# A change to a kernel

A Trainium2 kernel in Tile. Each change is traced through the code before it is run; then its result is given, and at the end why.

## The inputs

From the reference program:

~~~python
D_MODEL = 1024
BATCH = 1
SEQ = 512
DEPTH = 2
GRID_W = 64
CTX_LEN = 256
N_MIXERS = 3
EPS = 1e-6
POOL_WINDOWS = (2, 4, 8, 16)
POOL_GROUPS = 4
POOL_GW = D_MODEL // POOL_GROUPS
HEAD_DIM = 128
N_HEADS = D_MODEL // HEAD_DIM
N_KV_HEADS = N_HEADS // 2
QKV_WIDTH = (N_HEADS + 2 * N_KV_HEADS) * HEAD_DIM
ROPE_BASE = 10000.0
Q_BLOCK = 128
CHUNK = 128
GMLP_HALF = 2 * D_MODEL
GMLP_GROUPS = 8
GMLP_GW = GMLP_HALF // GMLP_GROUPS
D_FF = 4 * D_MODEL
kernel_name = "hybrid_pool_gqa_gmlp_dit_block"
_drawn_inputs = setup_inputs
def setup_inputs(seed: int = 0) -> dict:
    key = jax.random.key(seed)
    ks = jax.random.split(key, 24)
    f32 = jnp.float32
    D = D_MODEL
    nP, nA, nG = n_layers_of(0), n_layers_of(1), n_layers_of(2)
    def nrm(k, shape, s):
        return jax.random.normal(k, shape, f32) * s
    return {
        "x": nrm(ks[0], (BATCH, SEQ, D), 1.0),
        "c": nrm(ks[1], (BATCH, D), 1.0),
        "ctx": nrm(ks[2], (BATCH, CTX_LEN, D), 1.0),
        "c_ctx": nrm(ks[3], (D,), 1.0),
        "ada_w": nrm(ks[4], (DEPTH, D, 6 * D), 0.5 * D ** -0.5),
        "ada_b": nrm(ks[5], (DEPTH, 6 * D), 0.02),
        "norm_g": 1.0 + nrm(ks[6], (DEPTH, 2, D), 0.02),
        "mlp_w1": nrm(ks[7], (DEPTH, D, D_FF), D ** -0.5),
        "mlp_w2": nrm(ks[8], (DEPTH, D_FF, D), D_FF ** -0.5),
        "pool_w": nrm(ks[9], (nP, POOL_GROUPS, POOL_GW, POOL_GW), POOL_GW ** -0.5),
        "pool_scale": 1.0 + nrm(ks[10], (nP, D), 0.02),
        "attn_w_qkv": nrm(ks[11], (nA, D, QKV_WIDTH), D ** -0.5),
        "attn_w_o": nrm(ks[12], (nA, N_HEADS * HEAD_DIM, D), (N_HEADS * HEAD_DIM) ** -0.5),
        "attn_q_g": 1.0 + nrm(ks[13], (nA, HEAD_DIM), 0.02),
        "attn_k_g": 1.0 + nrm(ks[14], (nA, HEAD_DIM), 0.02),
        "gm_w_in": nrm(ks[15], (nG, D, 2 * GMLP_HALF), D ** -0.5),
        "gm_ln_g": 1.0 + nrm(ks[16], (nG, GMLP_HALF), 0.02),
        "gm_ln_b": nrm(ks[17], (nG, GMLP_HALF), 0.02),
        "gm_ws": nrm(ks[18], (nG, GMLP_GROUPS, CHUNK, CHUNK), CHUNK ** -0.5),
        "gm_bs": nrm(ks[19], (nG, GMLP_GROUPS, CHUNK), 0.02),
        "gm_w_out": nrm(ks[20], (nG, GMLP_HALF, D), GMLP_HALF ** -0.5),
        "final_g": 1.0 + nrm(ks[21], (D,), 0.02),
    }
def setup_inputs(seed=0):
    import zlib
    import numpy as np
    out = dict(_drawn_inputs(seed))
    spreads = {}
    factors = {'ctx': 5.938,
     'norm_g': 4.136,
     'pool_scale': 8.0,
     'attn_q_g': 26.809,
     'attn_k_g': 28.134,
     'final_g': 7.471}
    for name, (base, spread) in spreads.items():
        noise = np.random.default_rng([zlib.crc32(name.encode()), seed]).standard_normal(out[name].shape)
        drawn = base * np.exp(spread * noise) if base else spread * noise
        out[name] = __import__('jax').numpy.asarray(drawn.astype(out[name].dtype))
    for name, factor in factors.items():
        out[name] = (out[name] * factor).astype(out[name].dtype)
    return out
~~~

## The kernel

This version passes the check below. Parts that the changes do not touch are left out, as marked.

~~~python
import math
from contextlib import ExitStack
import concourse.bass as bass
import concourse.tile as tile
from concourse import mybir
from concourse._compat import with_exitstack
F32 = mybir.dt.float32
F32R = mybir.dt.float32r
AF = mybir.ActivationFunctionType
ALU = mybir.AluOpType
AX = mybir.AxisListType
P = 128
D = 1024
KT = D // P
SEQ = 512
CTX = 256
T = SEQ + CTX
FF = 4096
CH = 256
NCH = FF // CH
HD = 128
NH = 8
NKV = 4
EPS = 1e-6
WINDOWS = (2, 4, 8, 16)
PAD = 8
PADW = PAD + SEQ + PAD + CTX + PAD
LAT0 = PAD
CTX0 = PAD + SEQ + PAD
GRID_W = 64
PASSES = ((0, 0), (0, 1), (1, 0))
CG = 4
ADA_1 = (0, 2, 4, 5, 6, 1, 7, 3, 8, 9, 10, 11)
STRASSEN_FROM = (5, 4)
@with_exitstack
def dit_block_kernel(ctx: ExitStack, tc: tile.TileContext, xT, cols, adab, adaw, w1, w2, wqkv, wo,
                     poolw, gvec, rope, edge, eye, out):
    nc = tc.nc
    act, dve, pool, pe = nc.scalar, nc.vector, nc.gpsimd, nc.tensor
    def sb(stack, name, bufs):
        return stack.enter_context(tc.tile_pool(name=name, bufs=bufs))
    const = sb(ctx, "const", 1)
    big = sb(ctx, "big", 1)
    wp = sb(ctx, "wp", 4)
    ap_ = sb(ctx, "ap", 2)
    rp = sb(ctx, "rp", 2)
    sc = sb(ctx, "sc", 4)
    sm = sb(ctx, "sm", 4)
    mc = sb(ctx, "mc", 5)
    raws = sb(ctx, "raws", 2)
    mm, aux = (ctx.enter_context(tc.tile_pool(name=n, bufs=b, space=bass.MemoryType.PSUM))
               for n, b in (("mm", 2), ("aux", 4)))
    scope = ExitStack()
    praws = sb(scope, "praws", 7)
    pp = sb(scope, "pp", 1)
    accp, rbp = (sb(scope, "ss", 2), "ss"), (rp, "r")
    uid = [0]
    def new(p, shape, dt, tag, bufs=None):
        uid[0] += 1
        kw = {"bufs": bufs} if bufs else {}
        return p.tile(shape, dt, tag=tag, name=f"{tag}{uid[0]}", **kw)
    def ps_mm():
        return new(mm, [P, 1024], F32, "mm")
    def ps_aux():
        return new(aux, [P, 512], F32, "aux")
    def hilo(hi, lo, src, lo_eng=dve):
        act.activation(hi, src, AF.Copy)
        lo_eng.tensor_tensor(lo, src, hi.bitcast(F32), op=ALU.subtract)
    ident = const.tile([P, P], F32, tag="ident", name="ident")
    nc.sync.dma_start(ident, eye)
    pcol = const.tile([P, 8, KT], F32, tag="pcol", name="pcol")
    nc.sync.dma_start(pcol, cols)
    h_lat = big.tile([P, KT, SEQ], F32, tag="h_lat", name="h_lat")
    h_ctx = big.tile([P, KT, CTX], F32, tag="h_ctx", name="h_ctx")
    praw = (praws, [P, 1024], F32, "praw")
    ada_acc = ada_r = None
    early = []
    for k in range(0, KT, 2):
        nc.sync.dma_start(h_lat[:, k : k + 2], xT[:, k : k + 2, :SEQ])
        nc.sync.dma_start(h_ctx[:, k : k + 2], xT[:, k : k + 2, SEQ:])
        early.append(new(*praw))
        nc.sync.dma_start(early[-1], adaw[0, 2, k // 2])
    bcol = pp.tile([P, 2, 48], F32, tag="bcol", name="bcol")
    nc.sync.dma_start(bcol, adab)
    edges = pp.tile([P, 4, 2, PAD], F32, tag="edges", name="edges")
    nc.sync.dma_start(edges, edge)
    ones_r = const.tile([P, P], F32R, tag="ones", name="ones")
    one = new(sm, [P, P], F32, "dg", 2)
    dve.memset(one, 1.0)
    act.activation(ones_r, one, AF.Copy)
    ones = ones_r.bitcast(F32)
    neghalf = const.tile([P, 8], F32, tag="neghalf", name="neghalf")
    pool.memset(neghalf, -0.5)
    mod = [const.tile([P, 48, 2], F32, tag=f"mod{i}", name=f"mod{i}") for i in range(2)]
    dve.tensor_copy(mod[1], bcol[:, 1].unsqueeze(2).to_broadcast([P, 48, 2]))
    am = [[const.tile([P, KT, 2], F32, tag=f"am{i}{j}", name=f"am{i}{j}") for j in range(2)] for i in range(2)]
    gp = const.tile([P, KT, 2], F32, tag="gp", name="gp")
    s_f = const.tile([P, KT, 2], F32, tag="s_f", name="s_f")
    cc = pcol[:, 6:8, :].rearrange("p s k -> p k s")
    th = new(sm, [P, KT, 2], F32, "sm16", 2)
    act.activation(th, cc, AF.Tanh, scale=0.5)
    th2 = new(sm, [P, KT, 2], F32, "sm16", 2)
    dve.scalar_tensor_tensor(th2, th, 1.0, cc, op0=ALU.add, op1=ALU.mult)
    dve.tensor_scalar(s_f, th2, 0.5, None, op0=ALU.mult)
    s_w = new(pp, [P, KT, P // CG], F32, "s_w")
    dve.memset(s_w, 0.0)
    dve.tensor_copy(s_w[:, :, :2], s_f)
    def load_w(src, lo_eng=dve, ring=None, raw=None):
        t = new(wp, [P, 2, 1024], F32R, "w")
        if raw is None:
            raw = new(*(ring or (raws, [P, 1024], F32, "raw")))
            nc.sync.dma_start(raw, src)
        hilo(t[:, 0], t[:, 1], raw, lo_eng)
        return t
    def a_scale(i, j, k0, k1):
        ns = 1 if i and j else 2
        g = pcol[:, 2 * i + j, k0:k1].unsqueeze(2).to_broadcast([P, k1 - k0, ns])
        s = (1 + 3 * j) * 8
        dve.scalar_tensor_tensor(am[i][j][:, k0:k1, :ns], mod[i][:, s + k0 : s + k1, :ns], 1.0, g, op0=ALU.add, op1=ALU.mult)
    def ada_done(i, b):
        k0 = 4 * (b % 2)
        if b // 2 in (1, 4):
            a_scale(i, b // 2 // 3, k0, k0 + 4)
        if i == 0 and b // 2 == 2:
            g = pcol[:, 4, k0 : k0 + 4].unsqueeze(2).to_broadcast([P, 4, 2])
            dve.tensor_tensor(gp[:, k0 : k0 + 4], mod[0][:, 16 + k0 : 20 + k0], g, op=ALU.mult)
    def ada0_block(b):
        ps = ps_aux()
        for u in range(4):
            if early:
                t = early.pop(0)
            else:
                t = new(*praw)
                nc.sync.dma_start(t, adaw[0, b, u])
            for kk in range(2):
                kt = 2 * u + kk
                o = kt % CG * (P // CG)
                pe.matmul(ps[o : o + P // CG, :512], s_w[:, kt], t[:, kk * 512 : kk * 512 + 512],
                          start=kt < CG, stop=kt >= KT - CG)
        row = new(sc, [P, 512], F32, "sc")
        act.activation(row, ps[:, :512], AF.Copy)
        pt = ps_aux()
        for c in range(4):
            pe.transpose(pt[:, c * P : c * P + P], row[:, c * P : c * P + P], ident)
        tmp = new(sm, [P, 4, 2], F32, "sm8")
        sums = pt.rearrange("p (c j s) -> p c s j", c=4, j=CG)[:, :, :2]
        dve.tensor_reduce(tmp, sums, axis=AX.X, op=ALU.add)
        bias = bcol[:, 0, 4 * b : 4 * b + 4].unsqueeze(2).to_broadcast([P, 4, 2])
        dve.tensor_tensor(mod[0][:, 4 * b : 4 * b + 4], tmp, bias, op=ALU.add)
        ada_done(0, b)
    def ada1_block(b):
        streams = (0, 1) if b < 4 else (0,)
        acc = ada_acc
        for u in range(4):
            t = new(*praw)
            nc.sync.dma_start(t, adaw[1, b, u])
            for kk in range(2):
                w = t[:, kk * 512 : kk * 512 + 512]
                kt = 2 * u + kk
                for s in streams:
                    scal = s_f[:, kt, s : s + 1]
                    if kt == 0:
                        dve.tensor_scalar(acc[:, s], w, scal, None, op0=ALU.mult)
                    else:
                        dve.scalar_tensor_tensor(acc[:, s], w, scal, acc[:, s], op0=ALU.mult, op1=ALU.add)
        yield
        rows = []
        for s in streams:
            r = ada_r
            hilo(r[0], r[1], acc[:, s])
            ps = ps_aux()
            for x in range(2):
                pe.matmul(ps, ones_r, r[x], start=x == 0, stop=x == 1)
            row = new(sc, [1, 512], F32, "sc")
            act.activation(row, ps[:1], AF.Copy)
            rows.append(row)
        yield
        for s, row in zip(streams, rows):
            pt = ps_aux()
            for c in range(4):
                pe.transpose(pt[:, c : c + 1], row[:, c * P : c * P + P], ident[:1, :1])
            x = mod[1][:, 4 * b : 4 * b + 4, s]
            dve.tensor_tensor(x, pt[:, :4], x, op=ALU.add)
        ada_done(1, b)
    def hs(k0, k1, c0, n):
        if c0 < SEQ:
            return h_lat[:, k0:k1, c0 : c0 + n]
        return h_ctx[:, k0:k1, c0 - SEQ : c0 - SEQ + n]
    def new_m(name, ctx_too=True):
        parts = [[big.tile([P, KT, SEQ], F32R, tag=t, name=f"{name}_{t}") for t in ("m_hi", "m_lo")]]
        if ctx_too:
            parts.append([[mc.tile([P, 4, CTX], F32R, tag="mc", name=f"{name}_c{x}{i}") for i in range(2)] for x in range(2)])
        return parts
    def ms(m, x, k, c0, n):
        if c0 < SEQ:
            return m[0][x][:, k, c0 : c0 + n]
        k0, k = (k.start // 4, slice(k.start % 4, (k.stop - 1) % 4 + 1)) if isinstance(k, slice) else (k // 4, k % 4)
        return m[1][x][k0][:, k, c0 - SEQ : c0 - SEQ + n]
    def squares(acc, k, w, c0, n, place=None):
        if acc is None:
            acc = new(accp[0], [P, w, n], F32, accp[1]) if place is None else place
            act.activation(acc, hs(k, k + w, c0, n), AF.Square)
        else:
            sq = new(sc, [P, w, n], F32, "sc")
            act.activation(sq, hs(k, k + w, c0, n), AF.Square)
            dve.tensor_tensor(acc, acc, sq, op=ALU.add)
        return acc
    def all_squares(c0, n, place=None, k1=KT):
        acc, w = None, 512 // n if place is None else place.shape[1]
        for k in range(0, k1, w):
            acc = squares(acc, k, w, c0, n, place)
        return acc
    def spread_rstd(n, accs, bank=None):
        m = n // P
        ps, o = (ps_aux(), 256) if bank else (ps_mm(), 512)
        sums = [acc[:, j] for acc in accs for j in range(acc.shape[1])]
        for i in range(m):
            for j, x in enumerate(sums):
                pe.matmul(ps[:, i : i + 1], x[:, i * P : i * P + P], ones[:, :1], start=j == 0, stop=j == len(sums) - 1)
        var = new(sm, [P, m], F32, "sm8")
        dve.tensor_scalar(var, ps[:, :m], 1.0 / D, EPS, op0=ALU.mult, op1=ALU.add)
        rr = new(sm, [P, m], F32, "sm8")
        pool.tensor_tensor(rr, var, neghalf[:, :m], op=ALU.pow)
        for i in range(m):
            dg = new(sm, [P, P], F32, "dg", 2)
            dve.tensor_scalar(dg, ident, rr[:, i : i + 1], None, op0=ALU.mult)
            pe.matmul(ps[:, o + i * P : o + i * P + P], ones, dg, start=True, stop=True)
        return ps[:, o : o + n]
    def rstd(c0, n, acc=None, place=None, bank=None):
        ps = spread_rstd(n, [all_squares(c0, n) if acc is None else acc], bank)
        rb = new(rbp[0], [P, n], F32, rbp[1]) if place is None else place
        act.activation(rb, ps, AF.Copy)
        return rb
    def modulated(i, j, ranges, m, ctx_eng=dve):
        for k in range(0, KT, 2):
            for c0, n, rb in ranges:
                s = 0 if c0 < SEQ else 1
                w = 512 // n
                for k0 in range(k, k + 2, w):
                    t = new(sc, [P, w, n], F32, "sc")
                    (ctx_eng if s else dve).tensor_tensor(t, hs(k0, k0 + w, c0, n), rb.unsqueeze(1).to_broadcast([P, w, n]), op=ALU.mult)
                    for x in range(w):
                        a, b = am[i][j][:, k0 + x, s : s + 1], mod[i][:, 24 * j + k0 + x, s : s + 1]
                        if (k0 + x) % 2 == 0:
                            act.activation(t[:, x], t[:, x], AF.Identity, scale=a, bias=b)
                        else:
                            dve.tensor_scalar(t[:, x], t[:, x], a, b, op0=ALU.mult, op1=ALU.add)
                    hilo(ms(m, 0, slice(k0, k0 + w), c0, n), ms(m, 1, slice(k0, k0 + w), c0, n), t)
            yield
    def norm_steps(i, j, c0, n, m, acc=None, place=None, bank=None):
        rb = rstd(c0, n, acc, place, bank)
        yield
        yield from modulated(i, j, [(c0, n, rb)], m)
    def step(steps):
        while steps:
            try:
                next(steps[0])
                return
            except StopIteration:
                steps.pop(0)
    def run(*steps):
        steps = list(steps)
        while steps:
            step(steps)
    def add_gated(dt, ps, gate, c0, n):
        s = 0 if c0 < SEQ else 1
        h = hs(dt, dt + 1, c0, n)[:, 0]
        dve.scalar_tensor_tensor(h, ps, gate[:, dt, s : s + 1], h, op0=ALU.mult, op1=ALU.add)
    def blocks_of(ranges):
        for c0, n in ranges:
            while n > 0:
                k = min(n, 512 - c0 % 512)
                yield c0, k
                c0, n = c0 + k, n - k
    def m1_chunk(ws, outs, m, groups):
        n = max(c + n for rs in groups for c, n in rs)
        pss = []
        for _ in range(0, len(ws), 1024 // n):
            ps = ps_mm()
            pss.extend(ps[:, i * n : i * n + n] for i in range(1024 // n))
        for ranges in groups:
            for w, ps in zip(ws, pss):
                for k in range(KT):
                    for wx in range(2):
                        lhs = w[:, wx, k * P : k * P + P]
                        for ax in range(2 - wx):
                            for c0, cn in blocks_of(ranges):
                                pe.matmul(ps[:, c0 : c0 + cn], lhs, ms(m, ax, k, c0, cn),
                                          start=k + wx + ax == 0, stop=k == KT - 1 and wx == 1)
        for a, ps in zip(outs, pss):
            r = new(rp, [P, T], F32, "r")[:, :n]
            act.activation(r, ps, AF.Relu)
            hi = a[:, 0, :n]
            act.activation(hi, r, AF.Square)
            act.activation(r, r, AF.Square)
            dve.tensor_tensor(a[:, 1, :n], r, hi.bitcast(F32), op=ALU.subtract)
    def strassen_inputs(m, xs, tmp, cuts):
        def quarter(i, j):
            return [m[0][x][:, 4 * i : 4 * i + 4, 256 * j : 256 * j + 256] for x in range(2)]
        def total(dst, a, b, op):
            s, e = (new(tmp[0], [P, 4, 256], F32, tmp[1]) for _ in range(2))
            for o, x, eng in ((s, 0, dve), (e, 1, pool)):
                eng.tensor_tensor(o, a[x].bitcast(F32), b[x].bitcast(F32), op=op)
            dve.tensor_tensor(s, s, e, op=ALU.add)
            hilo(dst[0], dst[1], s)
        b11, b12, b21, b22 = (quarter(i, j) for i in range(2) for j in range(2))
        b7, b6, b1 = ([t[:, x] for x in range(2)] for t in xs)
        sums = ((b7, b21, b22, ALU.add), (b6, b11, b12, ALU.add), (b1, b11, b22, ALU.add),
                (b12, b12, b22, ALU.subtract), (b21, b21, b11, ALU.subtract))
        def steps(todo):
            for x in todo:
                total(*x)
                yield
        return (b22, b12, b21, b11, b7, b6, b1), [steps(sums[i:j]) for i, j in zip((0,) + cuts, cuts + (5,))]
    def m1_strassen(raw, inputs, a, op, m=None):
        op = op()
        a11, a12, a21, a22 = (raw[:, i, 512 * j : 512 * j + 512] for i in range(2) for j in range(2))
        ps, px, py = ps_mm(), ps_aux(), ps_aux()
        places = [ps[:, i * 256 : i * 256 + 256] for i in range(4)] + [px[:, :256], px[:, 256:], py[:, :256]]
        parts = [(a11, a12, ALU.add, -1), (a11, None, None, 1), (a22, None, None, 1), (a21, a22, ALU.add, -1),
                 (a12, a22, ALU.subtract, 1), (a21, a11, ALU.subtract, 1), (a11, a22, ALU.add, 1)]
        if m:
            parts += [(a12, None, None, 1), (a21, None, None, 1)]
        got = []
        for n, (x, y, how, sign) in enumerate(parts):
            w = op(n)
            got.append(w)
            if y is not None:
                t = new(sc, [P, 512], F32, "sc")
                pool.tensor_tensor(t, x, y, op=how)
                x = t
            if sign > 0:
                hilo(w[:, 0], w[:, 1], x, pool if n == 6 else dve)
            else:
                act.activation(w[:, 0], x, AF.Copy, scale=-1.0)
# ... lines 336 to 352 left out
        todo = [(c, c, 1, 5), (d, d, 0, 7)]
        if m:
            pc = ps_aux()
            for t, ws in enumerate(((got[1], got[7]), (got[8], got[2]))):
                for k in range(KT):
                    for wx in range(2):
                        for ax in range(2 - wx):
                            pe.matmul(pc[:, t * 256 : t * 256 + 256], ws[k // 4][:, wx, k % 4 * P : k % 4 * P + P],
                                      ms(m, ax, k, SEQ, CTX), start=k + wx + ax == 0, stop=k == KT - 1 and wx == 1)
            todo.append((new(sc, [P, 2, 256], F32, "sc"), pc.rearrange("p (q n) -> p q n", q=2), 2, 6))
        for r, src, o, stride in todo:
            hi, lo = (blocks[:, o + x : o + x + stride + 1 : stride] for x in (0, 3))
            act.activation(r, src, AF.Relu)
            act.activation(hi, r, AF.Square)
            act.activation(r, r, AF.Square)
            dve.tensor_tensor(lo, r, hi.bitcast(F32), op=ALU.subtract)
    beside = []
    def m2_chunk(ws, a, gate, ranges, side=None, start=(), at=6, each=None):
        blocks = list(blocks_of(ranges))
        for dt in range(KT):
            if dt in (4, 7):
                step(beside)
            if side is not None:
                if dt == at:
                    side.extend(start)
                step(side)
            if dt % 4 < 2:
                ps = ps_mm()
                places = [ps[:, c0 % SEQ + i * SEQ : c0 % SEQ + i * SEQ + n] for i, (c0, n) in enumerate(blocks)]
            else:
                places = [ps_aux()[:, :n] for _, n in blocks]
            for t in range(2):
                for wx in range(2):
                    lhs = ws[t][:, wx, dt * P : dt * P + P]
                    for ax in range(2 - wx):
                        for ps, (c0, n) in zip(places, blocks):
                            pe.matmul(ps, lhs, a[:, t, ax, c0 : c0 + n], start=t + wx + ax == 0,
                                      stop=t == 1 and wx == 1)
            for ps, (c0, n) in zip(places, blocks):
                add_gated(dt, ps, gate, c0, n)
            if each:
                each(dt)
    def mlp(i, m, total, last, first=None, between=None, ahead=None, strassen=None):
        gate = mod[i][:, 40:48]
        prev, acts, sides = None, [], []
        for c in range(NCH):
            w2s = ()
            if prev is not None and 5 <= c < NCH - 1:
                w2s = [load_w(w2[i, 2 * c - 2 + t]) for t in range(2)]
            if not acts:
                several = 2 if first and c == 0 else 1
                acts = [new(ap_, [P, 2, 2, T], F32R, "act") for _ in range(several)]
                if strassen and c > 1 and c >= strassen[0]:
                    raw = strassen[2]()
                    for t in range(2):
                        nc.sync.dma_start(raw[:, t], w1[i, 2 * c + t])
                    m1_strassen(raw, inputs, acts[0], strassen[3], m if total > SEQ else None)
                    ws = ()
                else:
                    ws = [load_w(w1[i, 2 * c + t]) for t in range(2 * several)]
                outs = [a[:, t] for a in acts for t in range(2)]
                if not ws:
                    pass
                elif several > 1:
                    m1_chunk(ws, outs, m, first)
                else:
                    for t in range(2):
                        m1_chunk(ws[t : t + 1], outs[t : t + 1], m, [[(0, total)]])
            a = acts.pop(0)
            if between:
                between(c)
            if c == NCH - 1:
                break
            if strassen and c == 1:
                strassen = strassen(m)
                inputs, sides = strassen[1]
            if prev is not None:
                side = [sides.pop(0)] if sides else []
                m2_chunk(w2s or [load_w(w2[i, 2 * c - 2 + t]) for t in range(2)], prev, gate, [(0, total)], side)
                run(*side)
            prev = a
        wa, wb = ([load_w(w2[i, 2 * c + t]) for t in range(2)] for c in (NCH - 2, NCH - 1))
        (rng, each, after), rest = last[0], last[1:]
        m2_chunk(wa, prev, gate, [rng])
        m2_chunk(wb, a, gate, [rng], each=each)
        side = []
        m2_chunk(wa, prev, gate, [(rest[0][0][0], sum(r[1] for r, _, _ in rest))], side, [after], 2)
        if ahead:
            ahead()
        after = ()
        for n, (rng, each, then) in enumerate(rest):
            m2_chunk(wb, a, gate, [rng], side, after, each=each)
            after = [then]
        run(*side)
        return after
    rbs = [rstd(0, SEQ), rstd(SEQ, CTX)]
    for b in (2, 3, 0, 1):
        ada0_block(b)
    rest = const.tile([P, KT, 2], F32, tag="rest", name="rest")
    for k in (0, 4):
        dve.tensor_tensor(rest[:, k : k + 4], mod[0][:, k : k + 4], mod[0][:, k : k + 4], op=ALU.subtract)
    pw = new(wp, [P, 2, 1024], F32, "w")
    nc.sync.dma_start(pw, poolw.rearrange("p (g n) -> p g n", g=2))
    for b in (4, 5):
        ada0_block(b)
    segs = ((0, 0, SEQ, LAT0), (1, SEQ, CTX, CTX0))
    accs = [None, None]
    for g in range(4):
        win = WINDOWS[g]
        if g < 2:
            buf = new(ap_, [P, 2, 2, PADW], F32, "act")
        else:
            buf = big.tile([P, 4096], F32, tag=("m_hi", "m_lo")[g - 2], name=f"pool{g}")
            buf = buf[:, : 4 * PADW].rearrange("p (i k n) -> p i k n", i=2, k=2)
        if g < 3:
            parts, engs = (slice(0, 2),), (dve,)
            ping = [new(pp, [P, 2, PADW], F32, "ping", 2) if g else buf[:, 1]]
        else:
            parts, engs = (slice(0, 1), slice(1, 2)), (dve, pool)
            ping = [new(mc, [P, 1, 1024], F32, "mc")[:, :, :PADW] for _ in range(2)]
        for z in (0, PAD + SEQ, PADW - PAD):
            pool.memset(buf[:, 0, :, z : z + PAD], 0.0)
        for kk in range(2):
            k = 2 * g + kk
            for s, c0, n, p0 in segs:
                dve.tensor_tensor(buf[:, 0, kk, p0 : p0 + n], hs(k, k + 1, c0, n)[:, 0], rbs[s], op=ALU.mult)
        places = [None] * 2
        for part, eng, pg in zip(parts, engs, ping):
            w = part.stop - part.start
            a = cur = buf[:, 0, part]
            free = [pg, buf[:, 1, part]]
            lo_, hi_ = 0, PADW
            for lv in range(g + 1):
                nxt = free[lv % 2]
                l, r = (1, 0) if lv == 0 else (2 ** (lv - 1), 2 ** (lv - 1))
                lo_, hi_ = lo_ + l, hi_ - r
                eng.tensor_tensor(nxt[:, :, lo_:hi_], cur[:, :, lo_ - l : hi_ - l], cur[:, :, lo_ + r : hi_ + r], op=ALU.add)
                cur = nxt
            for s, c0, n, p0 in segs:
                for e in range(2):
                    v = cur[:, :, p0 + e * (n - PAD) : p0 + e * (n - PAD) + PAD]
                    dve.tensor_tensor(v, v, edges[:, g, e].unsqueeze(1).to_broadcast([P, w, PAD]), op=ALU.mult)
            for s, c0, n, p0 in segs:
                v = cur[:, :, p0 : p0 + n]
                dve.scalar_tensor_tensor(v, v, 1.0 / win, a[:, :, p0 : p0 + n], op0=ALU.mult, op1=ALU.subtract)
                for kk in range(w):
                    k = 2 * g + part.start + kk
                    act.activation(v[:, kk], v[:, kk], AF.Identity, scale=am[0][0][:, k, s : s + 1], bias=rest[:, k, s : s + 1])
            for kk in range(w):
                places[part.start + kk] = cur[:, kk]
        for d in range(2):
            ps = ps_mm()
            for kc in range(2):
                o = (g % 2) * 512 + kc * 256 + d * P
                for s, c0, n, p0 in segs:
                    pe.matmul(ps[:, c0 : c0 + n], pw[:, g // 2, o : o + P], places[kc][:, p0 : p0 + n],
                              start=kc == 0, stop=kc == 1)
            for s, c0, n, p0 in segs:
                add_gated(2 * g + d, ps[:, c0 : c0 + n], gp, c0, n)
                accs[s] = squares(accs[s], 2 * g + d, 1, c0, n)
        if g in (1, 2):
            ada0_block((6, 8)[g - 1])
    rbs = [rstd(0, SEQ, accs[0]), rstd(SEQ, CTX, accs[1])]
    for b in (7, 9):
        ada0_block(b)
    m = new_m("m")
    run(modulated(0, 1, [(0, SEQ, rbs[0]), (SEQ, CTX, rbs[1])], m, pool))
    def between0(c):
        if c == 0:
            ada0_block(10)
            ada0_block(11)
        if 2 <= c < 14:
            beside.append(ada1_block(ADA_1[c - 2]))
            step(beside)
    parts = {}
    def lazy_m(name, ctx_too):
        if name not in parts:
            parts[name] = new_m(name, ctx_too)
        return parts[name]
    spot = {}
    def to_attn(c0, n):
        def place():
            if c0 not in spot:
                if c0 == SEQ:
                    spot[c0] = new(mc, [P, 2, 2, n], F32, "mc")
                else:
                    t = new(ap_, [P, 4, 2, n], F32, "act")
                    spot[0], spot[256] = t[:, :2], t[:, 2:]
            return spot[c0]
        def each(dt):
            if dt % 2:
                squares(place()[:, 0] if dt > 1 else None, dt - 1, 2, c0, n, place()[:, 0])
        def after():
            yield from norm_steps(1, 0, c0, n, lazy_m("a", True), place()[:, 0], place()[:, 1, 0])
        return (c0, n), each, after()
    last = [to_attn(SEQ, CTX), to_attn(0, 256), to_attn(256, 256)]
    kws = []
    def strassen0(m):
        nonlocal scope, praw, ada_acc, ada_r
        scope.close()
        scope = ExitStack()
        xsp, opp, rawp = sb(scope, "xs", 1), sb(scope, "op", 3), sb(scope, "pair", 1)
        xs = [xsp.tile([P, 2, 4, 256], F32R, tag=f"xs{i}", name=f"xs0{i}") for i in range(3)]
        praw = (raws, [P, 1024], F32, "raw")
        ada_acc = new(mc, [P, 2, 512], F32, "mc")
        ada_r = [xsp.tile([P, 512], F32R, tag=f"ada{x}", name=f"ada{x}") for x in range(2)]
        def op():
            got = {}
            def tile_of(n):
                for key, pair in (("a", (1, 2)), ("b", (7, 8))):
                    if n in pair:
                        if key not in got:
                            got[key] = new(wp, [P, 2, 2, 512], F32R, "w")
                        return got[key][:, n - pair[0]]
                return new(opp, [P, 2, 512], F32R, "op")
            return tile_of
        return STRASSEN_FROM[0], strassen_inputs(m, xs, (opp, "op"), (0, 1, 3)), lambda: new(rawp, [P, 2, 1024], F32, "pair"), op
    norm = mlp(0, m, T, last, between=between0, strassen=strassen0, ahead=lambda: kws.extend(load_w(wqkv[u], pool) for u in range(2)))
    am_ = lazy_m("a", True)
    scope.close()
    scope = ExitStack()
    kvp = sb(scope, "kvp", 1)
    accp = rbp = (mc, "mc")
    kk = kvp.tile([P, 2, NKV, T], F32R, tag="k", name="k")
    v = kvp.tile([P, 2, 6, NKV * HD], F32R, tag="v", name="v")
    tabs = big.tile([P, 4, 4, HD], F32, tag="h_ctx", name="tabs")
    scale = HD ** -0.5
    def project(ws, ps, width, tt):
        for k in range(KT):
            u, o = k * width // 1024, k * width % 1024
            for ax in range(2):
                lhs = ms(am_, ax, k, tt * P, P)
                for wx in range(2 - ax):
                    pe.matmul(ps, lhs, ws[u][:, wx, o : o + width], start=k + ax + wx == 0, stop=k == KT - 1 and ax == 1)
    def inv_rms(x, n):
        sq = new(sc, [P, n, HD], F32, "sc")
        act.activation(sq, x, AF.Square)
        ss = new(sm, [P, n], F32, "sm8")
        dve.tensor_reduce(ss, sq, axis=AX.X, op=ALU.add)
        dve.tensor_scalar(ss, ss, 1.0 / HD, EPS, op0=ALU.mult, op1=ALU.add)
        rr = new(sm, [P, n], F32, "rr", 4)
        pool.tensor_tensor(rr, ss, neghalf[:, :n], op=ALU.pow)
        return rr
    def rotated(ps, kind, t0, t, h):
        x = new(sc, [P, t, h, HD], F32, "sc")
        y = new(sc, [P, t, h, HD], F32, "sc")
        cos, sin = (tabs[:, 2 * kind + i, t0 : t0 + t] for i in range(2))
        p = ps.rearrange("p (t h c) -> p t h c", t=t, h=h)
        dve.tensor_tensor(x, p, cos.unsqueeze(2).to_broadcast([P, t, h, HD]), op=ALU.mult)
        for i, o in ((0, 64), (64, 0)):
            dve.tensor_tensor(y[:, :, :, i : i + 64], p[:, :, :, o : o + 64],
                              sin[:, :, i : i + 64].unsqueeze(2).to_broadcast([P, t, h, 64]), op=ALU.mult)
        dve.tensor_tensor(x, x, y, op=ALU.add)
        return x
    def k_tile(ws, tt):
        ps = ps_aux()
        project(ws, ps, NKV * HD, tt)
        yield
        ph = ps.rearrange("p (h c) -> p h c", h=NKV)
        rr = inv_rms(ph, NKV)
# ... lines 613 to 617 left out
        dve.tensor_tensor(x, x, rr.unsqueeze(2).to_broadcast([P, NKV, HD]), op=ALU.mult)
        yield
        pt = ps_aux()
# ... lines 621 to 624 left out
    def v_tile(ws, tt):
        ps = ps_aux()
        project(ws, ps, NKV * HD, tt)
        hilo(v[:, 0, tt], v[:, 1, tt], ps)
    def q_steps(ws, half, key):
        ps = ps_aux()
# ... lines 631 to 633 left out
        rr = inv_rms(ps.rearrange("p (n c) -> p n c", n=4), 4)
# ... lines 635 to 639 left out
        pt = ps_aux()
# ... lines 641 to 650 left out
        ps = ps_mm()
# ... lines 652 to 666 left out
    def turn(i, st):
        if i % 2 == 0:
            st["pT", i // 2] = new(ap_, [P, 2, 6, 256], F32R, "act")
        pT, pr, qq = st["pT", i // 2], st.pop(i), i % 2
        for b in range(2):
            pt = ps_aux()
            for k in range(3):
                o = (3 * b + k) * P
                pe.transpose(pt[:, k * P : k * P + P], pr[:, o : o + P], ident)
            hi, lo = (pT[:, x, 3 * b : 3 * b + 3, qq * P : qq * P + P] for x in range(2))
            hilo(hi, lo, pt[:, : 3 * P].rearrange("p (k q) -> p k q", k=3))
    def values(g, j, st):
        if j == 0:
            st["o"] = new(mc, [P, 2, 2, 256], F32R, "mc")
        o, pT = st["o"], st.pop(("pT", j))
        po = ps_aux()
        for px in range(2):
            for k in range(6):
                for vx in range(2 - px):
                    pe.matmul(po[:, :256], v[:, vx, k, g * HD : g * HD + HD], pT[:, px, k],
                              start=k + vx + px == 0, stop=k == 5 and px == 1)
        hilo(o[:, 0, j], o[:, 1, j], po[:, :256])
    def out_steps(half, o, ws, after):
        c0 = half * 256
# ... lines 691 to 703 left out
    def to_mlp(c0, n):
        return norm_steps(1, 1, c0, n, lazy_m("m2", False), bank=c0 > 0)
    TILES = (4, 5, 0, 1, 2, 3)
    ws = kws + [load_w(wqkv[u], (dve, pool)[u % 2]) for u in range(2, 4)]
# ... lines 708 to 711 left out
    gk = const.tile([P, HD], F32, tag="gk", name="gk")
# ... lines 713 to 715 left out
    def q_fill(g, ws):
        return [q_steps(ws, half, (g, half)) for half in range(2)]
# ... lines 718 to 724 left out
        for _ in range(1 + 2 * (n > 0)):
            step(norm)
    run(ks[4])
    prev = ks[5]
    fill = q_fill(0, [load_w(wqkv[8 + u], pool) for u in range(2)])
    ws = []
# ... lines 731 to 735 left out
        prev = fill[n]
# ... lines 737 to 763 left out
        def pair_done(g=g, half=half, i=i, ws=wos):
            values(g, i // 2, st)
            if i == 3:
                late.append(out_steps(half, st["o"], ws, to_mlp if g == NKV - 1 else None))
# ... lines 768 to 774 left out
    scope = ExitStack()
    accp, rbp = (sb(scope, "ss", 2), "ss"), (rp, "r")
    fin = sb(scope, "fin", 2)
    xsp = sb(scope, "xs", 1)
    def strassen1(m):
        def op():
            spare = new(big, [P, 2, 2, 512], F32R, "h_ctx")
            return lambda n: new(mc, [P, 2, 512], F32R, "mc") if n < 5 else spare[:, n - 5]
        xs = [xsp.tile([P, 2, 4, 256], F32R, tag=f"xs{i}", name=f"xs{i}") for i in range(3)]
        return STRASSEN_FROM[1], strassen_inputs(m, xs, (mc, "mc"), (1, 3)), lambda: new(fin, [P, 2, 1024], F32, "fin"), op
    def finish(c0, n):
        got = {}
        def each(dt):
            if dt == 0:
                got["t"] = new(fin, [P, KT, n], F32, "fin")
            got["acc"] = squares(got.get("acc"), dt, 1, c0, n)
        def after():
            rb, t, eng = spread_rstd(n, [got["acc"]]), got["t"], dve
            for k in range(KT):
                act.activation(t[:, k], hs(k, k + 1, c0, n)[:, 0], AF.Copy, scale=pcol[:, 5, k : k + 1])
            if c0 == 0:
                src, rb, eng = rb, new(rp, [P, n], F32, "r"), pool
                act.activation(rb, src, AF.Copy)
            for k in range(0, KT, 2):
                eng.tensor_tensor(t[:, k : k + 2], t[:, k : k + 2], rb.unsqueeze(1).to_broadcast([P, 2, n]), op=ALU.mult)
                nc.sync.dma_start(out[:, k : k + 2, c0 : c0 + n], t[:, k : k + 2])
                yield
# ... lines 802 to 804 left out
def _col(a):
    import numpy as np
    a = np.asarray(a)
    return np.moveaxis(a.reshape(a.shape[:-1] + (a.shape[-1] // P, P)), -1, 0)
def _halves(a):
    return a.reshape(a.shape[:-1] + (-1, 2, 2, 32)).swapaxes(-3, -2).reshape(a.shape)
# ... lines 811 to 817 left out
    adaw = np.asarray(inputs["ada_w"]).reshape(2, 4, 2, P, 12, 512).transpose(0, 4, 1, 3, 2, 5).reshape(2, 12, 4, P, 1024)
    w1 = np.asarray(inputs["mlp_w1"]).reshape(2, KT, P, FF // P, P).transpose(0, 3, 2, 1, 4).reshape(2, FF // P, P, D)
# ... lines 820 to 829 left out
    pw = np.asarray(inputs["pool_w"])[0].reshape(4, 2, P, 256).transpose(2, 0, 1, 3).reshape(P, 2048)
# ... lines 831 to 840 left out
    edge = np.ones((4, 2, PAD), f)
# ... lines 842 to 845 left out
    edge = np.broadcast_to(edge, (P, 4, 2, PAD))
    got = [xt, _col(cols), _col(inputs["ada_b"]), adaw, w1, w2, wg, wo, pw, gvec, rope, edge, np.eye(P, dtype=f)]
    return [np.ascontiguousarray(a, dtype=f) for a in got]
def kernel(**inputs):
# ... lines 850 to 854 left out
    for i, a in enumerate(arrays_of(inputs)):
        named[f"in_{i}_dram"] = a
        args.append(nc.dram_tensor(f"in_{i}_dram", a.shape, F32, kind="ExternalInput").ap())
    args.append(nc.dram_tensor("out_0_dram", (P, KT, SEQ), F32, kind="ExternalOutput").ap())
# ... lines 859 to 864 left out
~~~

## The check

Each version is built for the chip and then run in the instruction-level simulator with its race detector on. The run must end, and the outputs must be finite and agree with the reference within bounds. A version can fail by a data race, a semaphore race, a deadlock, NaN or inf, wrong values, a read of memory that it has not written, or a refusal by the build. The simulator fills memory that was never written with NaN and refuses most reads of bytes that still belong to an earlier tile. Tile gives a tile its slot at its first write; tiles of one tag take their slots in the order in which the code first writes them, while other ready work may be reordered; a deadlock over slots is found when the kernel is built. The race detector takes semaphore waits and drains, with what follows from them, as order. Queue order serves between TensorE's matmuls and transposes, except in the row-tile case below; on another engine it does not order a compute instruction's write after an earlier compute instruction's read, whatever the distance. It also counts as data races, when nothing orders them, two engines on one PSUM bank and 32-partition quadrant, reads included; two matmuls from different row tiles of one tiling mode into one bank and quadrant; and two Pool instructions in which different Q7 cores both read or both write the same 16 partitions, the cores being counted from each operand's start partition. A wait on an engine's compute instruction covers its earlier compute instructions. Most reads of SBUF or PSUM bytes last written under another tensor's name are refused, padding included.

## Change 1, to the kernel above

~~~diff
--- before.py
+++ after.py
@@ -53,7 +53,7 @@
     scope = ExitStack()
     praws = sb(scope, "praws", 7)
     pp = sb(scope, "pp", 1)
-    accp, rbp = (sb(scope, "ss", 2), "ss"), (rp, "r")
+    accp, rbp = (mc, "mc"), (rp, "r")
     uid = [0]
     def new(p, shape, dt, tag, bufs=None):
         uid[0] += 1
@@ -74,16 +74,18 @@
     h_ctx = big.tile([P, KT, CTX], F32, tag="h_ctx", name="h_ctx")
     praw = (praws, [P, 1024], F32, "praw")
     ada_acc = ada_r = None
-    early = []
+    edges = pp.tile([P, 4, 2, PAD], F32, tag="edges", name="edges")
+    nc.sync.dma_start(edges, edge)
     for k in range(0, KT, 2):
         nc.sync.dma_start(h_lat[:, k : k + 2], xT[:, k : k + 2, :SEQ])
         nc.sync.dma_start(h_ctx[:, k : k + 2], xT[:, k : k + 2, SEQ:])
-        early.append(new(*praw))
-        nc.sync.dma_start(early[-1], adaw[0, 2, k // 2])
     bcol = pp.tile([P, 2, 48], F32, tag="bcol", name="bcol")
     nc.sync.dma_start(bcol, adab)
-    edges = pp.tile([P, 4, 2, PAD], F32, tag="edges", name="edges")
-    nc.sync.dma_start(edges, edge)
+    early = [new(*praw) for _ in range(4)]
+    for u in range(4):
+        nc.sync.dma_start(early[u], adaw[0, 2, u])
+    pw = pp.tile([P, KT, 256], F32, tag="pw", name="pw")
+    nc.sync.dma_start(pw, poolw.rearrange("p (k n) -> p k n", k=KT))
     ones_r = const.tile([P, P], F32R, tag="ones", name="ones")
     one = new(sm, [P, P], F32, "dg", 2)
     dve.memset(one, 1.0)
@@ -210,9 +212,8 @@
         for k in range(0, k1, w):
             acc = squares(acc, k, w, c0, n, place)
         return acc
-    def spread_rstd(n, accs, bank=None):
+    def rstd_cols(n, accs, ps):
         m = n // P
-        ps, o = (ps_aux(), 256) if bank else (ps_mm(), 512)
         sums = [acc[:, j] for acc in accs for j in range(acc.shape[1])]
         for i in range(m):
             for j, x in enumerate(sums):
@@ -221,7 +222,11 @@
         dve.tensor_scalar(var, ps[:, :m], 1.0 / D, EPS, op0=ALU.mult, op1=ALU.add)
         rr = new(sm, [P, m], F32, "sm8")
         pool.tensor_tensor(rr, var, neghalf[:, :m], op=ALU.pow)
-        for i in range(m):
+        return rr
+    def spread_rstd(n, accs, bank=None):
+        ps, o = (ps_aux(), 256) if bank else (ps_mm(), 512)
+        rr = rstd_cols(n, accs, ps)
+        for i in range(n // P):
             dg = new(sm, [P, P], F32, "dg", 2)
             dve.tensor_scalar(dg, ident, rr[:, i : i + 1], None, op0=ALU.mult)
             pe.matmul(ps[:, o + i * P : o + i * P + P], ones, dg, start=True, stop=True)
@@ -287,7 +292,10 @@
                             for c0, cn in blocks_of(ranges):
                                 pe.matmul(ps[:, c0 : c0 + cn], lhs, ms(m, ax, k, c0, cn),
                                           start=k + wx + ax == 0, stop=k == KT - 1 and wx == 1)
+        m1_done(outs, pss)
+    def m1_done(outs, pss):
         for a, ps in zip(outs, pss):
+            n = ps.shape[1]
             r = new(rp, [P, T], F32, "r")[:, :n]
             act.activation(r, ps, AF.Relu)
             hi = a[:, 0, :n]
@@ -392,9 +400,9 @@
                 add_gated(dt, ps, gate, c0, n)
             if each:
                 each(dt)
-    def mlp(i, m, total, last, first=None, between=None, ahead=None, strassen=None):
+    def mlp(i, m, total, last, first=None, between=None, ahead=None, strassen=None, acts=()):
         gate = mod[i][:, 40:48]
-        prev, acts, sides = None, [], []
+        prev, acts, sides = None, list(acts), []
         for c in range(NCH):
             w2s = ()
             if prev is not None and 5 <= c < NCH - 1:
@@ -445,82 +453,135 @@
             after = [then]
         run(*side)
         return after
-    rbs = [rstd(0, SEQ), rstd(SEQ, CTX)]
-    for b in (2, 3, 0, 1):
-        ada0_block(b)
-    rest = const.tile([P, KT, 2], F32, tag="rest", name="rest")
-    for k in (0, 4):
-        dve.tensor_tensor(rest[:, k : k + 4], mod[0][:, k : k + 4], mod[0][:, k : k + 4], op=ALU.subtract)
-    pw = new(wp, [P, 2, 1024], F32, "w")
-    nc.sync.dma_start(pw, poolw.rearrange("p (g n) -> p g n", g=2))
-    for b in (4, 5):
-        ada0_block(b)
-    segs = ((0, 0, SEQ, LAT0), (1, SEQ, CTX, CTX0))
+    bands = pp.tile([P, 4, 3, P + 2 * PAD], F32, tag="bands", name="bands")
+    steps = [pp.tile([P, P + 4 * PAD], F32, tag=f"step{i}", name=f"step{i}") for i in range(3)]
+    for z in (0, P + 2 * PAD):
+        pool.memset(steps[0][:, z : z + 2 * PAD], 0.0)
+    dve.tensor_copy(steps[0][:, 2 * PAD : 2 * PAD + P], ident)
+    cur, lo_, hi_ = steps[0], 0, P + 4 * PAD
+    for g, win in enumerate(WINDOWS):
+        nxt = steps[1 + g % 2]
+        l, r = (1, 0) if g == 0 else (2 ** (g - 1), 2 ** (g - 1))
+        lo_, hi_ = lo_ + l, hi_ - r
+        dve.tensor_tensor(nxt[:, lo_:hi_], cur[:, lo_ - l : hi_ - l], cur[:, lo_ + r : hi_ + r], op=ALU.add)
+        cur = nxt
+        for e in range(3):
+            todo = [(bands[:, g, e, 1:], cur[:, PAD + 1 : 3 * PAD + P], PAD + 1)]
+            if e:
+                o = PAD if e == 1 else P
+                v = new(sm, [P, PAD], F32, "sm8")
+                dve.tensor_tensor(v, cur[:, PAD + o : 2 * PAD + o], edges[:, g, e - 1], op=ALU.mult)
+                todo.append((bands[:, g, e, o : o + PAD], v, PAD + o))
+            for dst, src, o in todo:
+                dve.scalar_tensor_tensor(dst, src, 1.0 / win, steps[0][:, o : o + dst.shape[1]], op0=ALU.mult, op1=ALU.subtract)
+    segs = ((0, 0, SEQ), (1, SEQ, CTX))
+    turned = [t[:, i] for t in [big.tile([P, 4, D], F32, tag=t, name=f"turned_{t}") for t in ("m_hi", "m_lo")] for i in range(4)]
+    for s, c0, n in segs:
+        rr = rstd_cols(n, [all_squares(c0, n)], ps_aux())
+        for i in range(n // P):
+            ps = ps_mm()
+            for k in range(KT):
+                pe.transpose(ps[:, k * P : k * P + P], hs(k, k + 1, c0 + i * P, P)[:, 0], ident)
+            act.activation(turned[c0 // P + i], ps, AF.Copy, scale=rr[:, i : i + 1])
+    pooled = [new(ap_, [P, 2, 2, T], F32, "act").rearrange("p a b n -> p (a b) n") for _ in range(2)]
+    def pool_tile(k):
+        g, ps = k // 2, ps_mm()
+        w = WINDOWS[g] // 2
+        for s, c0, n in segs:
+            for i in range(n // P):
+                e = 1 if i == 0 else 2 if i == n // P - 1 else 0
+                a = PAD if e == 1 else PAD + 1 - w
+                b = PAD + P if e == 2 else PAD + P + w
+                o = c0 + i * P - PAD
+                pe.matmul(ps[:, o + a : o + b], turned[c0 // P + i][:, k * P : k * P + P], bands[:, g, e, a:b],
+                          start=i == 0, stop=i == n // P - 1, skip_group_check=True)
+        dst = pooled[k // 4][:, k % 4]
+        if k % 2:
+            act.activation(dst, ps[:, :T], AF.Copy)
+        else:
+            dve.tensor_copy(dst, ps[:, :T])
+    aw = [new(wp, [P, KT, 256], F32, "w") for _ in range(2)]
+    def scaled_weights(k0, k1):
+        for k in range(k0, k1):
+            act.activation(aw[0][:, k], pw[:, k], AF.Copy, scale=am[0][0][:, k, 0:1])
+            dve.tensor_scalar(aw[1][:, k], pw[:, k], am[0][0][:, k, 1:2], None, op0=ALU.mult)
     accs = [None, None]
-    for g in range(4):
-        win = WINDOWS[g]
-        if g < 2:
-            buf = new(ap_, [P, 2, 2, PADW], F32, "act")
-        else:
-            buf = big.tile([P, 4096], F32, tag=("m_hi", "m_lo")[g - 2], name=f"pool{g}")
-            buf = buf[:, : 4 * PADW].rearrange("p (i k n) -> p i k n", i=2, k=2)
-        if g < 3:
-            parts, engs = (slice(0, 2),), (dve,)
-            ping = [new(pp, [P, 2, PADW], F32, "ping", 2) if g else buf[:, 1]]
-        else:
-            parts, engs = (slice(0, 1), slice(1, 2)), (dve, pool)
-            ping = [new(mc, [P, 1, 1024], F32, "mc")[:, :, :PADW] for _ in range(2)]
-        for z in (0, PAD + SEQ, PADW - PAD):
-            pool.memset(buf[:, 0, :, z : z + PAD], 0.0)
-        for kk in range(2):
-            k = 2 * g + kk
-            for s, c0, n, p0 in segs:
-                dve.tensor_tensor(buf[:, 0, kk, p0 : p0 + n], hs(k, k + 1, c0, n)[:, 0], rbs[s], op=ALU.mult)
-        places = [None] * 2
-        for part, eng, pg in zip(parts, engs, ping):
-            w = part.stop - part.start
-            a = cur = buf[:, 0, part]
-            free = [pg, buf[:, 1, part]]
-            lo_, hi_ = 0, PADW
-            for lv in range(g + 1):
-                nxt = free[lv % 2]
-                l, r = (1, 0) if lv == 0 else (2 ** (lv - 1), 2 ** (lv - 1))
-                lo_, hi_ = lo_ + l, hi_ - r
-                eng.tensor_tensor(nxt[:, :, lo_:hi_], cur[:, :, lo_ - l : hi_ - l], cur[:, :, lo_ + r : hi_ + r], op=ALU.add)
-                cur = nxt
-            for s, c0, n, p0 in segs:
-                for e in range(2):
-                    v = cur[:, :, p0 + e * (n - PAD) : p0 + e * (n - PAD) + PAD]
-                    dve.tensor_tensor(v, v, edges[:, g, e].unsqueeze(1).to_broadcast([P, w, PAD]), op=ALU.mult)
-            for s, c0, n, p0 in segs:
-                v = cur[:, :, p0 : p0 + n]
-                dve.scalar_tensor_tensor(v, v, 1.0 / win, a[:, :, p0 : p0 + n], op0=ALU.mult, op1=ALU.subtract)
-                for kk in range(w):
-                    k = 2 * g + part.start + kk
-                    act.activation(v[:, kk], v[:, kk], AF.Identity, scale=am[0][0][:, k, s : s + 1], bias=rest[:, k, s : s + 1])
-            for kk in range(w):
-                places[part.start + kk] = cur[:, kk]
+    def mix_group(g):
         for d in range(2):
             ps = ps_mm()
-            for kc in range(2):
-                o = (g % 2) * 512 + kc * 256 + d * P
-                for s, c0, n, p0 in segs:
-                    pe.matmul(ps[:, c0 : c0 + n], pw[:, g // 2, o : o + P], places[kc][:, p0 : p0 + n],
+            for s, c0, n in segs:
+                for kc in range(2):
+                    k = 2 * g + kc
+                    pe.matmul(ps[:, c0 : c0 + n], aw[s][:, k, d * P : d * P + P], pooled[k // 4][:, k % 4, c0 : c0 + n],
                               start=kc == 0, stop=kc == 1)
-            for s, c0, n, p0 in segs:
                 add_gated(2 * g + d, ps[:, c0 : c0 + n], gp, c0, n)
                 accs[s] = squares(accs[s], 2 * g + d, 1, c0, n)
-        if g in (1, 2):
-            ada0_block((6, 8)[g - 1])
+    for k in range(4):
+        pool_tile(k)
+    ada0_block(2)
+    scaled_weights(0, 4)
+    for k in range(4, 8):
+        pool_tile(k)
+    ada0_block(4)
+    mix_group(0)
+    ada0_block(3)
+    scaled_weights(4, 8)
+    mix_group(1)
+    ada0_block(5)
+    mix_group(2)
+    ada0_block(6)
+    mix_group(3)
+    ada0_block(8)
     rbs = [rstd(0, SEQ, accs[0]), rstd(SEQ, CTX, accs[1])]
-    for b in (7, 9):
-        ada0_block(b)
     m = new_m("m")
-    run(modulated(0, 1, [(0, SEQ, rbs[0]), (SEQ, CTX, rbs[1])], m, pool))
+    making = modulated(0, 1, [(0, SEQ, rbs[0]), (SEQ, CTX, rbs[1])], m, pool)
+    ws = [load_w(w1[0, t]) for t in range(2)]
+    act0 = new(ap_, [P, 2, 2, T], F32R, "act")
+    pss = [ps_mm()[:, :T] for _ in range(2)]
+    for k0 in range(0, KT, 4):
+        if k0:
+            ada0_block(7)
+            ada0_block(9)
+        for k in range(k0, k0 + 4):
+            if k % 2 == 0:
+                next(making)
+            for w, ps in zip(ws, pss):
+                for wx in range(2):
+                    lhs = w[:, wx, k * P : k * P + P]
+                    for ax in range(2 - wx):
+                        for _, c0, n in segs:
+                            pe.matmul(ps[:, c0 : c0 + n], lhs, ms(m, ax, k, c0, n),
+                                      start=k + wx + ax == 0, stop=k == KT - 1 and wx == 1)
+    run(making)
+    m1_done([act0[:, t] for t in range(2)], pss)
+    def rest_of_shift():
+        rest = s_w[:, :, :2]
+        dve.tensor_tensor(rest, mod[0][:, :KT], mod[0][:, :KT], op=ALU.subtract)
+        ps = ps_aux()
+        for kc in range(2):
+            for g in range(4):
+                o = g * (P // CG)
+                pe.matmul(ps[o : o + P // CG, :256], s_w[:, 2 * g + kc], pw[:, 2 * g + kc], start=kc == 0, stop=kc == 1)
+        row = new(sc, [P, 256], F32, "sc")
+        act.activation(row, ps[:, :256], AF.Copy)
+        pt = ps_aux()
+        for d in range(2):
+            pe.transpose(pt[:, d * P : d * P + P], row[:, d * P : d * P + P], ident)
+        left = new(sm, [P, 4, 2, 2], F32, "sm16", 2)
+        dve.tensor_tensor(left, pt[:, :256].rearrange("p (d g s) -> p g d s", d=2, g=4)[:, :, :, :2],
+                          gp.rearrange("p (g d) s -> p g d s", d=2), op=ALU.mult)
+        for k in range(KT):
+            for s, c0, n in segs:
+                h = hs(k, k + 1, c0, n)[:, 0]
+                act.activation(h, h, AF.Identity, bias=left[:, k // 2, k % 2, s : s + 1])
     def between0(c):
         if c == 0:
             ada0_block(10)
             ada0_block(11)
+            ada0_block(0)
+        if c == 1:
+            ada0_block(1)
+            rest_of_shift()
         if 2 <= c < 14:
             beside.append(ada1_block(ADA_1[c - 2]))
             step(beside)
@@ -567,7 +628,7 @@
                 return new(opp, [P, 2, 512], F32R, "op")
             return tile_of
         return STRASSEN_FROM[0], strassen_inputs(m, xs, (opp, "op"), (0, 1, 3)), lambda: new(rawp, [P, 2, 1024], F32, "pair"), op
-    norm = mlp(0, m, T, last, between=between0, strassen=strassen0, ahead=lambda: kws.extend(load_w(wqkv[u], pool) for u in range(2)))
+    norm = mlp(0, m, T, last, between=between0, strassen=strassen0, acts=[act0], ahead=lambda: kws.extend(load_w(wqkv[u], pool) for u in range(2)))
     am_ = lazy_m("a", True)
     scope.close()
     scope = ExitStack()
~~~

### Trace

1. The diff, hunk by hunk.
- accp becomes (mc, "mc"); the first "ss" pool goes.
- The edges DMA moves first, the four early adaw loads follow h, and pw becomes a pp tile [P, 8, 256].
- spread_rstd is split into rstd_cols and the rest; m1_chunk's tail becomes m1_done.
- mlp takes acts.
- Pooling turns into banded matmuls: steps, bands, turned (tags m_hi, m_lo), pooled (act), aw (w), mix_group.
- MLP chunk 0 is computed outside mlp into act0, interleaved with modulated.
- Ada blocks 0 and 1 move into between0, with rest_of_shift, which rewrites s_w and adds to h.

2. Space in the first scope. Added to pp: pw 8192, bands 4·3·144·4 = 6912, steps 3·640 = 1920, in all 17024 bytes. Removed: ping 2·6336 = 12672, ss 4096, rest 64, in all 16832. Net of these: +192. Visible total: const about 2976, big 57344, wp 32768, ap 24576, rp 6144, sc 8192, sm 1408, mc 20480, raws 8192, praws 28672, pp 18688 = 209440. The Trainium skill's SBUF page gives about 208 KiB usable. That leaves about 3,400 bytes beside the visible tiles, so it fits.

3. Are all bytes of steps written before being read? steps[0]: memsets cover 0:16 and 144:160, the ident copy covers 16:144. g=0 writes steps[1][1:160] from 0:159 and 1:160. g=1 writes steps[2][2:159] from 1:158 and 3:160. g=2 writes steps[1][4:157] from steps[2][2:155] and 6:159. g=3 writes steps[2][8:153] from steps[1][4:149] and 12:157. The bands read takes 9:152, inside every range. Closed.

4. Do the bands describe the same window? The old code gives out[t] = the sum of x[t-w/2 .. t+w/2-1]. With identity at column 16+p, cur[p, 16+t] is one exactly when p lies in that range. Band column q stands for t = q-8, with src from column 9 to q=1. The subtrahend steps[0][9:152] is aligned with it. Edges: e=1 reads cur 16:24 for q 8:16 (t 0..7) and subtracts steps[0][16:24]; e=2 reads 136:144 for q 128:136 (t 120..127). Each multiplies before 1/win, as before. Column q=0 is unwritten, but the lowest a is 9-8 = 1 and the highest b is 144. Closed.

5. pool_tile ranges for window 16 (w=8). i=0: columns 0:136, start. i=1: o=120, a=1, b=144, columns 121:264. i=3: o=376, a=1, b=136, columns 377:512. Context: i=0 gives 512:648, i=1 gives 633:768. No output crosses column 512, the bank boundary. Does an unstarted matmul over half-written columns go wrong? The skill's PSUM page says that without first_mm it adds where the bit is set and overwrites where it is clear. Only i=0 clears the bank, and 121:136 carry set bits while 136:264 are clear. Both kinds of column come right. No two groups are open in one bank. Edge outputs get no neighbour's terms: t 0..7 and the last eight come from one token tile each.

6. turned: the transposes of hs(..., P)[:, 0] fill eight 128-column blocks, then ACT copies 1024 columns with scale rr[:, i:i+1]. rstd_cols puts tokens in partitions (x stationary, ones moving), so rr is per token, as needed. The indexes are 0..5; entries 6 and 7 are neither written nor read. pool_tile takes tokens as the contraction and yields [channel, t]. Operand sides agree.

7. Weights. poolw is laid out (g, kc, n), so pw[:, 2g+kc] is right, and aw[s][:, k, d·P:] picks output half d. aw[0] uses stream 0, aw[1] stream 1. The scale needs am[0][0]: block 2 precedes scaled_weights(0,4), block 3 precedes (4,8). gp[:, 0:4] comes from block 4 before groups 0 and 1, gp[:, 4:8] from block 5 before groups 2 and 3. The first block called is 2, matching the early loads of adaw[0, 2, u].

8. Interleaved chunk 0. Could modulated read unset parameters? k 0..3 need blocks 6 and 8, both issued; at k0=4 blocks 7 and 9 run before next(making). The trips of next at k=0, 2, 4, 6 build pairs 0-1 through 6-7 before the matmuls of those k. Each PSUM bank has one start (k+wx+ax == 0) and its stop at k=7, wx=1. m1_done writes both halves of act0[:, t]. n = ps.shape[1] is 768 here and keeps its former value in m1_chunk.

9. Slots, as a deadlock question. mm: two held by pss, while blocks 7 and 9 use only ps_aux; the rstd banks come before pss. act: pooled takes both, act0 is first written after mix_group(3). w: aw two, ws two. r: rbs holds two until modulated ends, and m1_done's r tiles come after. mc: two square accumulators, then accs two, then four m parts, then ada_acc; accs are last read in rstd, before the m parts are written. praws: four early of seven. m_hi and m_lo are free after the last pool_tile. No cycle appears.

10. acts=[act0] in mlp: c=0 skips the loading branch and pops it; at c=1 acts is empty, w1 tiles 2 and 3 load, and prev=act0 meets w2 tiles 0 and 1. Blocks 10 and 11 supply gate columns 40:48 earlier, in between(0).

11. rest_of_shift overwrites s_w: does an ada0 block still need it? Issued by then: 2, 4, 3, 5, 6, 8, 7, 9, 10, 11, 0, 1, all twelve. It runs in between(1), before strassen(m) closes pp and praws. Its four M=32 outputs occupy four quadrants with one start each, so all 128 rows are written before the copy. pt columns are (d, g, s), rearranged to [P, 4, 2, 2], matched with gp as (g d). Column (g, d) is channel tile 2g+d, used as left[:, k//2, k%2].

12. The shift is added to h after the second norm was taken: are values altered? rest is mod minus mod, zero for finite values, as the old rest was. left is therefore zero and h is unchanged. Writing h on ACT in place is tracked against the earlier and later readers.

13. Operands. No Pool instruction touches PSUM; the new memsets are on SBUF. DVE takes at most one PSUM tensor (pt with gp, ps with h). Fp32 matmul pairs match fp32 with fp32. accp is rebound to mc again later, so closing the old scope leaves no user of "ss". Left-out lines (scores and others) are not judged; none is seen to use the removed names.

14. Weighing: no fault was met. The riskiest access is the overlapping banded accumulation in pool_tile, closed by `start=i == 0` with the written-bit rule; next is the reuse of s_w, closed by the twelve blocks before it. Small remaining risk lies in the few KiB of space and in the treatment of `skip_group_check=True`. The forecast is a pass.

Verdict before the run: it passes the check (chance of passing: 87 in 100).

### Result

The version passed the check.

## Why change 1 passed

A near version deadlocked:

~~~text
DeadlockException: Deadlock detected!
Tile turned_m_hi_193 (needed by I-249, InstActivation from kernel.py::485) is waiting for a slot of tag 'm_hi' of pool 'big' (bufs=1); all of that tag's slots are held by turned_m_hi_192.
Tile mm31_260 (needed by I-261, InstMatmult from kernel.py::484) is waiting for a slot of tag 'mm' of pool 'mm' (bufs=2); all of that tag's slots are held by mm29_240, mm30_250.
Tile praw103_587 (needed by I-588, InstDMACopy from kernel.py::136) is waiting for a slot of tag 'praw' of pool 'praws' (bufs=7); all of that tag's slots are held by praw100_575, praw101_579, praw102_583, praw86_521, praw87_525, praw88_529, praw89_533.
[cut]
~~~

From that version to this one:

~~~diff
--- before.py
+++ after.py
@@ -476,5 +476,5 @@
                 dve.scalar_tensor_tensor(dst, src, 1.0 / win, steps[0][:, o : o + dst.shape[1]], op0=ALU.mult, op1=ALU.subtract)
     segs = ((0, 0, SEQ), (1, SEQ, CTX))
-    turned = [big.tile([P, 4, D], F32, tag=t, name=f"turned_{t}")[:, i] for t, n in (("m_hi", 4), ("m_lo", 2)) for i in range(n)]
+    turned = [t[:, i] for t in [big.tile([P, 4, D], F32, tag=t, name=f"turned_{t}") for t in ("m_hi", "m_lo")] for i in range(4)]
     for s, c0, n in segs:
         rr = rstd_cols(n, [all_squares(c0, n)], ps_aux())
~~~

The break is in `turned`, six token tiles of 1024 fp32 that must all live at once: every `pool_tile(k)` reads `turned[c0 // P + i]` for all six, and the last reader is `pool_tile(7)`. Tags `m_hi` and `m_lo` sit in `big`, with one slot each.

The passing line calls `big.tile([P, 4, D], ...)` once per tag in the inner list and then slices with `for i in range(4)`. That makes two tiles, eight slices, six of them used.

The near version put `big.tile(...)` inside the loop over `i`, so each trip made a new tile and kept one slice: four of tag `m_hi`, two of `m_lo`. The message shows it. `turned_m_hi_193`, needed by the `InstActivation`, waits for the slot held by `turned_m_hi_192`. That first tile cannot be released, because every `pool_tile(k)` up to `pool_tile(7)` still has to read it, and none of them can finish without the later tiles.

The other lines are likely consequences: `mm29_240` and `mm30_250` hold transposes whose copy-out cannot go on, and the praw loads stall behind them.

The deciding rule, that a tile call asks for its own slot of the tag and holds it until its last access, comes from the message and the check's slot rule. Tile found this while building, so no program reached a chip.

The trace in hindsight. Step 9 counts live tiles for mm, act, w, r, mc and praws. For the tags that broke the near version it says only that "m_hi and m_lo are free after the last pool_tile". It does not count how many `big.tile` calls share each one-slot tag, and step 6 only counts indexes 0 to 5. So the closest risk was passed over, not closed.

Recounted, step 2's visible total of 209440 bytes holds, as do step 5's column ranges. The pass settles the doubts left in step 14 about space and `skip_group_check=True` for the build and simulator; no chip run is shown. Step 13 left `scores` and other omitted lines unjudged.

To carry over. When a change builds a list of slices from tiles of a one-slot tag, check whether the tile call runs once per tag or once per slice, and whether all the slices must be live together.
